# Two-layer trunk with windowed attention, Fourier mixing and gated merges

A Trainium2 kernel in Tile, and a series of changes to it. Each change is traced through the code, then its result is given.

The kernel runs two layers over three 512-token chunks (one prompt chunk, two sample chunks), with activations kept transposed in SBUF and intermediate results in DRAM tiles such as `GU`, `FX` and `K`. Most fp32 matmul operands are split into a rounded high part by the scalar engine and a remainder by the vector or GpSimd engine. The tensor engine then mostly forms three products per pair, and `Pair` uses a seven-product block scheme for the two sample chunks. The phases are Python generators: `run` advances a main generator and, at a given start and rate, an auxiliary one, which fixes the code order. Tile orders engines and DMAs by the accesses traced in that code order, and slots of a tag are reused once all accessors of the old tile are done.

## The inputs

The reference program's inputs, by name, type and shape:

~~~text
x_prompt: float32 [1, 512, 1024]
x_sample: float32 [1, 1024, 1024]
p_prompt: float32 [2, 1, 512, 256]
p_sample: float32 [2, 1, 1024, 256]
ln1: float32 [2, 1024]
w_in: float32 [2, 1024, 4352]
sink: float32 [2, 8]
w_fmix: float32 [2, 4, 128, 128]
w_ao: float32 [2, 512, 1024]
w_fo: float32 [2, 512, 1024]
w_out: float32 [2, 1024, 1024]
w_pe: float32 [2, 256, 1024]
ln_pg: float32 [2, 1024]
w_pg: float32 [2, 1024, 1024]
ln_f: float32 [1024]
~~~

## The kernel

This version passes the check below.

~~~python
import math
from contextlib import ExitStack
import numpy as np
import concourse.bass as bass
import concourse.tile as tile
from concourse import mybir
from concourse._compat import with_exitstack
F32 = mybir.dt.float32
F32R = mybir.dt.float32r
I32 = mybir.dt.int32
AF = mybir.ActivationFunctionType
ALU = mybir.AluOpType
PSUM = bass.MemoryType.PSUM
DRAM = bass.MemoryType.DRAM
P = 128
D = 1024
KD = D // P
DEPTH = 2
T = 512
SEQS = ((0, 512, (0,)), (1, 1024, (1, 2)))
CHUNK_SEQ = (0, 1, 1)
CHUNK_POS = (0, 0, 512)
NCH = 3
EPS = 1e-6
MT_K, MT_V, MT_Q, MT_GA, MT_U, MT_GF, MT_G = 0, 1, 2, 6, 10, 14, 18
NMT = 34
PAIR = (1, 2)
BUFS = dict(act=45, wt=0, scr=16, tiny=12, stat=20)
PS_BUFS = dict(mm=3, sc=2, o=1, misc=2)
@with_exitstack
def trunk(ctx: ExitStack, tc: tile.TileContext, x, p, w_in, w_af, w_out, w_pe, w_pg, w_fm,
          ln, sink, rope, ident, mask, dftc, tab0, tab1, alt, y):
    nc = tc.nc
    V, S, G, PE, SY = nc.vector, nc.scalar, nc.gpsimd, nc.tensor, nc.sync
    cpool = ctx.enter_context(tc.tile_pool(name="const", bufs=1))
    sb = ctx.enter_context(tc.tile_pool(name="sb", bufs=1))
    ps = ctx.enter_context(tc.tile_pool(name="ps", bufs=1, space=PSUM))
    dr = ctx.enter_context(tc.tile_pool(name="dr", bufs=1, space=DRAM))
    count, turn = [0], [0]
    def nm(s):
        count[0] += 1
        return f"{s}{count[0]}"
    def sbt(shape, dt, tag, bufs=None):
        return sb.tile(shape, dt, tag=tag, name=nm(tag), bufs=bufs or BUFS[tag])
    def scr():
        return sbt([P, T], F32, "scr")
    def big(shape, dt=F32):
        return sbt(shape, dt, "act")
    def wt(shape, dt=F32):
        return sbt(shape, dt, "act")
    def pst(tag):
        return ps.tile([P, T], F32, tag=tag, name=nm(tag), bufs=PS_BUFS[tag])
    def any_ps():
        turn[0] += 1
        return pst(("mm", "sc", "mm", "sc", "mm", "o")[turn[0] % 6])
    def mm_ps():
        return pst("mm")
    def dram(shape, name):
        return dr.tile(shape, F32, tag=name, name=name)
    def f(t):
        return t.bitcast(F32)
    def hi_lo(hi, lo, src, lo_eng):
        S.copy(hi, src)
        lo_eng.tensor_tensor(lo, src, f(hi), op=ALU.subtract)
    def halves(src, lo_eng):
        t = big([P, 2, T], F32R)
        hi_lo(t[:, 0, :], t[:, 1, :], src, lo_eng)
        return t
    def mm3_steps(out, ws, xs, each):
        n = len(ws)
        for i, ((wh, wl), (xh, xl)) in enumerate(zip(ws, xs)):
            PE.matmul(out, wh, xh, start=i == 0, stop=False)
            PE.matmul(out, wh, xl, start=False, stop=False)
            PE.matmul(out, wl, xh, start=False, stop=i == n - 1)
            if (i + 1) % each == 0 and i + 1 < n:
                yield
    def mm3(out, ws, xs):
        for _ in mm3_steps(out, ws, xs, len(ws)):
            pass
    def const(src, shape, name):
        t = cpool.tile(shape, F32, tag=name, name=name)
        SY.dma_start(t, src)
        return t
    ln_sb = const(ln, [P, 5, KD], "ln_sb")
    mean_sb = cpool.tile([P, 1], F32, tag="mean_sb", name="mean_sb")
    V.memset(mean_sb, 1.0 / D)
    ident_sb = cpool.tile([P, P], F32, tag="ident_sb", name="ident_sb")
    mask_sb = cpool.tile([P, 3 * P], F32, tag="mask_sb", name="mask_sb")
    sink_sb = cpool.tile([P, DEPTH, 8], F32, tag="sink_sb", name="sink_sb")
    nsink_sb = cpool.tile([P, DEPTH, 8], F32, tag="nsink_sb", name="nsink_sb")
    dftc_sb = cpool.tile([P, 2, 2, P], F32R, tag="dftc_sb", name="dftc_sb")
    alt_sb = cpool.tile([P, 2], F32R, tag="alt_sb", name="alt_sb")
    def late_constants():
        SY.dma_start(mask_sb, mask)
        SY.dma_start(sink_sb, sink.partition_broadcast(P))
        V.tensor_scalar_mul(nsink_sb, sink_sb, -1.0)
        raw = big([P, 2, P])
        SY.dma_start(raw, dftc)
        hi_lo(dftc_sb[:, :, 0, :], dftc_sb[:, :, 1, :], raw, V)
        raw = big([P, 2])
        SY.dma_start(raw, alt)
        V.tensor_copy(alt_sb, raw)
    H = [dram([KD, P, T], f"h{c}") for c in range(NCH)]
    Q = [dram([P, 8, T], f"q{c}") for c in range(NCH)]
    K = [dram([P, 2, 2, s[1]], f"k{s[0]}") for s in SEQS]
    VV = [dram([s[1] // P, P, 2 * P], f"v{s[0]}") for s in SEQS]
    U = [dram([4, P, s[1]], f"u{s[0]}") for s in SEQS]
    GU = [dram([8, P, T], f"gu{c}") for c in range(NCH)]
    GT = [dram([2 * KD, P, T], f"gt{c}") for c in range(NCH)]
    FX = [dram([P, 8, T], f"fx{c}") for c in range(NCH)]
    CW = dram([P, 2, 2, 4 * P], "cw")
    TAB = [dram([P, 4, 2, s[1] // 512, s[1] // 4], f"tab{s[0]}") for s in SEQS]
    PL = [[dram([KD, P, T], f"pl{l}{c}") for c in range(NCH)] for l in range(DEPTH)]
    class Weights:
        def __init__(self, sources, engs):
            self.sources, self.engs, self.raw, self.w, self.at = sources, engs, {}, {}, 0
        def load(self, i):
            if i < len(self.sources):
                self.raw[i] = wt([P, KD, P])
                for r in (slice(0, 4), slice(4, 8)):
                    SY.dma_start(self.raw[i][:, r], self.sources[i][:, r])
        def split(self, i):
            if i < len(self.sources):
                self.w[i] = []
                for r, eng in zip((slice(0, 4), slice(4, 8)), self.engs):
                    t = wt([P, 2, 4, P], F32R)
                    hi_lo(t[:, 0], t[:, 1], self.raw[i][:, r], eng)
                    self.w[i] += [(t[:, 0, k, :], t[:, 1, k, :]) for k in range(4)]
        def start(self):
            self.load(0)
            self.load(1)
            yield
            self.split(0)
        def get(self):
            i = self.at
            self.at += 1
            self.load(i + 2)
            self.split(i + 1)
            return self.w.pop(i)
    class Pair:
        ORDER = ("A11", "S2", "S1", "S3", "A12", "A22", "S4")
        def __init__(self, sources):
            self.sources, self.a, self.w = sources, {}, {}
        def load(self, p):
            if 2 * p < len(self.sources):
                r0, r1 = wt([P, KD, P]), wt([P, KD, P])
                SY.dma_start(r0, self.sources[2 * p])
                SY.dma_start(r1, self.sources[2 * p + 1])
                self.a[p] = dict(A11=r0[:, :4], A12=r0[:, 4:], A21=r1[:, :4], A22=r1[:, 4:])
        def prepare(self, n):
            for b in range(len(self.w), min(n + 1, 7 * (len(self.sources) // 2))):
                p, i = divmod(b, 7)
                a, name = self.a[p], self.ORDER[i]
                if name == "S2":
                    a["S1"], a["S2"] = sbt([P, 4, P], F32, "scr"), sbt([P, 4, P], F32, "scr")
                    G.tensor_tensor(a["S1"], a["A21"], a["A22"], op=ALU.add)
                    G.tensor_tensor(a["S2"], a["S1"], a["A11"], op=ALU.subtract)
                elif name == "S3":
                    a["S3"] = sbt([P, 4, P], F32, "scr")
                    G.tensor_tensor(a["S3"], a["A11"], a["A21"], op=ALU.subtract)
                elif name == "S4":
                    a["S4"] = a["S2"]
                    G.tensor_tensor(a["S4"], a["A12"], a["S2"], op=ALU.subtract)
                t = wt([P, 2, 4, P], F32R)
                hi_lo(t[:, 0], t[:, 1], a[name], V if i % 2 else G)
                self.w[b] = [(t[:, 0, k, :], t[:, 1, k, :]) for k in range(4)]
        def steps(self, p, x, finish, lead):
            a, b, c = pst("mm"), pst("mm"), pst("mm")
            def product(i, bank, xs, first):
                if i == 2:
                    self.load(p + 1)
                self.prepare(7 * p + i + lead)
                for k, ((wh, wl), (xh, xl)) in enumerate(zip(self.w[7 * p + i], x[xs])):
                    for n, (w, v) in enumerate(((wh, xh), (wh, xl), (wl, xh))):
                        PE.matmul(bank, w, v, start=first and k == 0 and n == 0, stop=k == 3 and n == 2,
                                  skip_group_check=True)
                    if k == 1:
                        yield
            yield from product(0, a, "B11", True)
            s1 = scr()
            S.copy(s1, a)
            yield
            yield from product(1, b, "T2", True)
            q = scr()
            V.tensor_tensor(q, b, s1, op=ALU.add)
            yield
            yield from product(2, c, "T1", True)
            yield
            yield from product(3, b, "T3", False)
            v = scr()
            V.tensor_tensor(v, b, s1, op=ALU.add)
            yield
            yield from product(4, a, "B21", False)
            finish(0, 0, a, False)
            V.tensor_tensor(v, c, v, op=ALU.add)
            finish(1, 1, v, True)
            yield
            yield from product(5, b, "T4", False)
            V.tensor_tensor(s1, b, s1, op=ALU.add)
            finish(1, 0, s1, True)
            yield
            yield from product(6, c, "B22", False)
            V.tensor_tensor(q, c, q, op=ALU.add)
            finish(0, 1, q, True)
            yield
    late = []
    def after(n, fn):
        late.append([n, fn])
    def tick():
        due = [e for e in late if e[0] <= 1]
        late[:] = [e for e in late if e[0] > 1]
        for e in late:
            e[0] -= 1
        for _, fn in due:
            fn()
    def split(h, gain, k):
        t = big([P, 2, T], F32R)
        g = ln_sb[:, gain, k : k + 1]
        S.activation(t[:, 0, :], h, AF.Copy, scale=g)
        V.scalar_tensor_tensor(t[:, 1, :], h, g, f(t[:, 0, :]), op0=ALU.mult, op1=ALU.subtract)
        return t[:, 0, :], t[:, 1, :]
    class Norm:
        def __init__(self):
            self.acc = None
        def add(self, h, eng=G):
            if self.acc is None:
                self.acc = scr()
                S.activation(self.acc, h, AF.Square)
            else:
                sq = scr()
                S.activation(sq, h, AF.Square)
                eng.tensor_tensor(self.acc, self.acc, sq, op=ALU.add)
        def stats(self):
            st = pst("misc")
            for j in range(4):
                PE.matmul(st[:, j : j + 1], self.acc[:, j * P : (j + 1) * P], mean_sb, start=True, stop=True)
            v, r, z = (sbt([P, 4], F32, "tiny") for _ in range(3))
            V.tensor_scalar(v, st[:, 0:4], EPS, None, op0=ALU.add)
            V.tensor_scalar(r.bitcast(I32), v.bitcast(I32), 1, None, op0=ALU.arith_shift_right)
            V.tensor_scalar(r.bitcast(I32), r.bitcast(I32), -1.0, float(0x5F3759DF), op0=ALU.mult, op1=ALU.add)
            for _ in range(3):
                V.scalar_tensor_tensor(z, r, -0.5, r, op0=ALU.mult, op1=ALU.mult)
                V.tensor_tensor(z, z, v, op=ALU.mult)
                V.scalar_tensor_tensor(r, z, 1.5, r, op0=ALU.add, op1=ALU.mult)
            self.r = r
        def scale(self):
            rb_ps, r = pst("misc"), self.r
            for j in range(4):
                PE.transpose(rb_ps[:, j * P : (j + 1) * P], r[:, j : j + 1].to_broadcast([P, P]), ident_sb)
            rb = scr()
            V.tensor_copy(rb, rb_ps)
            return rb
    def normed(h, k, gain, rb):
        V.scalar_tensor_tensor(h, h, ln_sb[:, gain, k : k + 1], rb, op0=ALU.mult, op1=ALU.mult)
    def two(t):
        return t[:, 0, :], t[:, 1, :]
    def pair_parts(x, b11, b12, b21, b22):
        t1, t2 = scr(), scr()
        x["B11"].append(two(halves(b11, V)))
        V.tensor_tensor(t1, b12, b11, op=ALU.subtract)
        V.tensor_tensor(t2, b22, t1, op=ALU.subtract)
        x["T2"].append(two(halves(t2, V)))
        x["T1"].append(two(halves(t1, V)))
        V.tensor_tensor(b12, b22, b12, op=ALU.subtract)
        x["T3"].append(two(halves(b12, V)))
        x["B21"].append(two(halves(b21, V)))
        V.tensor_tensor(b21, b21, t2, op=ALU.subtract)
        x["T4"].append(two(halves(b21, V)))
        x["B22"].append(two(halves(b22, V)))
    def pair_normed(x, gain, rbs, tile, rows):
        for k in rows:
            hs = [[tile(i, kk) for i in range(2)] for kk in (k, k + 4)]
            for j in range(2):
                for i in range(2):
                    normed(hs[j][i], k + 4 * j, gain, rbs[i])
            yield
            pair_parts(x, hs[0][0], hs[0][1], hs[1][0], hs[1][1])
            yield
    class Projection:
        def __init__(self, l, chunks):
            self.rope = {}
            for i in range(2):
                for c in chunks:
                    self.rope[c, i] = big([P, 2, T])
                    at = slice(CHUNK_POS[c], CHUNK_POS[c] + T)
                    SY.dma_start(self.rope[c, i], rope[i, :, :, at].rearrange("i p t -> p i t"))
        def roped(self, out, c, i):
            a, b = scr(), scr()
            V.tensor_tensor(a, out, self.rope[c, i][:, 0, :], op=ALU.mult)
            V.stream_shuffle(b, out, [j ^ 8 if i else j ^ 1 for j in range(32)])
            G.tensor_tensor(b, b, self.rope[c, i][:, 1, :], op=ALU.mult)
            V.tensor_tensor(a, a, b, op=ALU.add)
            return halves(a, V)
        def transposed(self, a, c):
            s, pos = CHUNK_SEQ[c], CHUNK_POS[c]
            tp = pst("misc")
            for j in range(4):
                PE.transpose(tp[:, j * P : (j + 1) * P], a[:, j * P : (j + 1) * P], ident_sb)
            t = big([P, 4, 4, 64], F32R)
            tv = tp.rearrange("p (j h d) -> p j h d", j=4, h=2)
            S.copy(t[:, :, 0:4:3, :], tv)
            V.tensor_tensor(t[:, :, 1:3, :], tv, f(t[:, :, 0:4:3, :]), op=ALU.subtract)
            SY.dma_start(VV[s][pos // P : pos // P + 4].rearrange("j p d -> p j d"),
                         f(t).rearrange("p j h d -> p j (h d)"))
        def finish(self, m, c, out, in_sbuf):
            s, pos = CHUNK_SEQ[c], CHUNK_POS[c]
            def copied():
                if in_sbuf:
                    return out
                a = scr()
                S.copy(a, out)
                return a
            if m == MT_K:
                t = self.roped(out, c, 0)
                for r in (0, 64):
                    for kv in range(2):
                        SY.dma_start(K[s][r : r + 64, kv, :, pos : pos + T], f(t)[64 * kv : 64 * kv + 64])
            elif m == MT_V:
                a = copied()
                after(1, lambda: self.transposed(a, c))
            elif m < MT_GA:
                t = self.roped(out, c, 1) if m == MT_Q else halves(out, V)
                for i in range(2):
                    r = 64 * i + 16 * (m - MT_Q)
                    SY.dma_start(Q[c][r : r + 16].rearrange("d h t -> (d h) t"), f(t)[:, i, :])
            elif MT_U <= m < MT_GF:
                SY.dma_start(U[s][m - MT_U, :, pos : pos + T], copied())
            elif m < MT_G:
                b = scr()
                S.activation(b, out, AF.Tanh, scale=0.5)
                V.scalar_tensor_tensor(b, b, 1.0, out, op0=ALU.add, op1=ALU.mult)
                SY.dma_start(GU[c][m - MT_GA if m < MT_U else 4 + m - MT_GF], b)
            else:
                a = out if in_sbuf else scr()
                S.activation(a, out, AF.Tanh, scale=0.5)
                SY.dma_start(GT[c][m - MT_G], a)
    def first_prompt(parts):
        us, n = [], Norm()
        for k in range(0, KD, 2):
            us.append(big([P, 2, T]))
            SY.dma_start(us[-1], x[0, k : k + 2].rearrange("k p t -> p k t"))
        yield
        for k in range(KD):
            n.add(us[k // 2][:, k % 2, :], V)
            yield
        n.stats()
        yield
        yield from prompt_normed(parts, 0, n, us)
    def prompt_normed(parts, l, n, hs):
        if l:
            n.stats()
            yield
            yield
        rb = n.scale()
        yield
        for k in range(KD):
            h = hs[k // 2][:, k % 2, :]
            normed(h, k, l, rb)
            parts.append(two(halves(h, V)))
            yield
    def project_prompt(l, parts, ws, following):
        p = Projection(l, (0,))
        for m in range(NMT):
            if m >= NMT - 3:
                next(following, None)
            w, out = ws.get(), mm_ps()
            yield from mm3_steps(out, w, parts, 2)
            tick()
            p.finish(m, 0, out, False)
            yield
    def project_pair(l, x, ws, following):
        p = Projection(l, PAIR)
        for m in range(0, NMT, 2):
            for n, _ in enumerate(ws.steps(m // 2, x, lambda i, j, out, sb: p.finish(m + i, PAIR[j], out, sb),
                                           3 if m < MT_GA else 2)):
                if m == NMT - 2 and n % 7 == 3:
                    next(following, None)
                tick()
                yield
    def mixed(c, tiles, parts):
        ts = []
        for k in tiles:
            ts.append(scr())
            SY.dma_start(ts[-1], FX[c][:, k, :])
            yield
            if len(ts) == 3:
                parts[c].append(two(halves(ts.pop(0), V)))
        for t in ts:
            parts[c].append(two(halves(t, V)))
            yield
    def merge(l, chunks, parts, ws, bank, groups):
        last = l == DEPTH - 1
        merged = {c: [] for c in chunks}
        outs = {c: [] for c in chunks}
        for m in range(KD):
            w = ws.get()
            for c in chunks:
                ga, gf = scr(), scr()
                SY.dma_start(ga, GT[c][2 * m])
                SY.dma_start(gf, GT[c][2 * m + 1])
                ao, fo = bank(), bank()
                mm3(ao, w[:4], parts[c][:4])
                tick()
                yield
                mm3(fo, w[4:], parts[c][4:])
                V.scalar_tensor_tensor(ga, ga, 1.0, ao, op0=ALU.add, op1=ALU.mult)
                V.scalar_tensor_tensor(gf, gf, 1.0, fo, op0=ALU.add, op1=ALU.mult)
                if len(chunks) == 1:
                    G.tensor_tensor(gf, ga, gf, op=ALU.add)
                    outs[c].append(two(halves(gf, V)))
                else:
                    if m % 2 == 0:
                        merged[c].append(big([P, 2, T]))
                    G.tensor_tensor(merged[c][-1][:, m % 2, :], ga, gf, op=ALU.add)
                yield
        if len(chunks) > 1:
            for c in chunks:
                outs[c] = [two(halves(merged[c][k // 2][:, k % 2, :], V)) for k in range(KD)]
        hs, norm, rb = {c: [] for c in chunks}, {c: Norm() for c in chunks}, {}
        for m in range(KD):
            w = ws.get()
            for c in chunks:
                out = bank()
                old = scr()
                SY.dma_start(old, x[c, m] if l == 0 else H[c][m])
                yield from mm3_steps(out, w, outs[c], 4)
                tick()
                if m % 2 == 0:
                    hs[c].append(big([P, 2, T]))
                h = hs[c][-1][:, m % 2, :]
                V.scalar_tensor_tensor(h, out, 0.25, old, op0=ALU.mult, op1=ALU.add)
                norm[c].add(h)
                yield
        parts = {c: [split(hs[c][k // 2][:, k % 2, :], 2 + l, k) for k in range(KD)] for c in chunks}
        norm2, norm = norm, {c: Norm() for c in chunks}
        def finish(m, c, out):
            if m == 0:
                rb[c] = norm2[c].scale()
            pl, a = scr(), scr()
            SY.dma_start(pl, PL[l][c][m])
            V.tensor_tensor(a, out, rb[c], op=ALU.mult)
            S.activation(a, a, AF.Tanh, scale=0.5)
            V.scalar_tensor_tensor(a, a, 1.0, pl, op0=ALU.add, op1=ALU.mult)
            h = hs[c][m // 2][:, m % 2, :]
            V.scalar_tensor_tensor(h, a, 0.5, h, op0=ALU.mult, op1=ALU.add)
            norm[c].add(h, V if m > 3 else G)
            if not last:
                SY.dma_start(H[c][m], h)
        def result(c):
            r = norm[c].scale()
            for m in range(KD):
                o, h, g = scr(), hs[c][m // 2][:, m % 2, :], ln_sb[:, 4, m : m + 1]
                if m % 3 == 2:
                    S.activation(h, h, AF.Copy, scale=g)
                    G.tensor_tensor(o, h, r, op=ALU.mult)
                else:
                    V.scalar_tensor_tensor(o, h, g, r, op0=ALU.mult, op1=ALU.mult)
                SY.dma_start(y[c, m], o)
        for group in groups:
            for m in range(KD):
                w = ws.get()
                for c in group:
                    out = bank()
                    yield from mm3_steps(out, w, parts[c], 4)
                    tick()
                    if m == 0:
                        norm2[c].stats()
                        after(min(2, len(group)), lambda c=c, out=out: finish(0, c, out))
                    else:
                        finish(m, c, out)
                    yield
            if last:
                for c in group:
                    after(1, norm[c].stats)
                    after(4, lambda c=c: result(c))
        done.append((hs, norm))
    def embed(l):
        def load(c):
            raw = big([P, 2, T])
            SY.dma_start(raw, p[l, c].rearrange("k p t -> p k t"))
            return raw
        ws, raws = {}, []
        for k in range(2):
            raws.append(big([P, 2, T]))
            SY.dma_start(raws[-1], w_pe[l, k].rearrange("p (i d) -> p i d", i=2))
            if k == 0:
                raw = load(0)
        yield
        for i in range(2):
            for k in range(2):
                ws[k, i] = halves(raws[k][:, i, :], V if k else G)
                if i + k == 0:
                    ts = [halves(raw[:, j, :], V) for j in range(2)]
        yield
        for c in range(NCH):
            if c:
                ts = [halves(raw[:, k, :], V) for k in range(2)]
            parts = [two(t) for t in ts]
            if c + 1 < NCH:
                raw = load(c + 1)
            yield
            for m in range(KD):
                o = slice(m % 4 * P, m % 4 * P + P)
                out = pst("mm")
                mm3(out, [(ws[k, m // 4][:, 0, o], ws[k, m // 4][:, 1, o]) for k in range(2)], parts)
                a = scr()
                S.copy(a, out)
                S.dma_start(PL[l][c][m], a)
                yield
    def attention(l, chunks, slim):
        units = [(c, b, kv) for c in chunks for b in range(4) for kv in range(2)]
        blocks = {}
        lo, up = slice(0, 64), slice(64, 128)
        def window(c, b):
            qb, n_blocks = CHUNK_POS[c] // P + b, SEQS[CHUNK_SEQ[c]][1] // P
            return qb, max(qb - 1, 0), min(qb + 2, n_blocks)
        def load(u):
            c, b, kv = units[u]
            s, (qb, k0, k1) = CHUNK_SEQ[c], window(c, b)
            if kv == 0:
                blocks[c, b] = {}
            q = sbt([P, 4, P], F32R, "scr")
            SY.dma_start(f(q), Q[c][:, 4 * kv : 4 * kv + 4, b * P : (b + 1) * P])
            kw = big([P, 2, (k1 - k0) * P], F32R)
            SY.dma_start(f(kw), K[s][:, kv, :, k0 * P : k1 * P])
            blocks[c, b][kv] = dict(kw=kw, q=q)
            if kv == 0:
                vw = big([P, k1 - k0, 2 * P], F32R)
                SY.dma_start(f(vw), VV[s][k0:k1].rearrange("j p d -> p j d"))
                blocks[c, b]["vw"] = vw
        def scores(u):
            c, b, kv = units[u]
            qb, k0, k1 = window(c, b)
            W = (k1 - k0) * P
            msk = mask_sb[:, (k0 - qb + 1) * P : (k1 - qb + 1) * P]
            q, kw = blocks[c, b][kv]["q"], blocks[c, b][kv]["kw"]
            mx, nmx, rs, es, rd = (sbt([P, 4], F32, "stat") for _ in range(5))
            probs = []
            for i in range(4):
                head = 4 * kv + i
                sc = pst("sc")
                for j in range(2):
                    PE.matmul(sc[:, :W], q[:, i, :], kw[:, j, :], start=j == 0, stop=j == 1)
                if i % 2 == 0:
                    t = big([P, 2, W])
                pr, e = t[:, i % 2, :], slice(i, i + 1)
                probs.append(pr)
                V.tensor_tensor_reduce(out=pr, in0=sc[:, :W], in1=msk, scale=1.0, scalar=-3.0e38,
                                       op0=ALU.add, op1=ALU.max, accum_out=mx[:, e])
                V.scalar_tensor_tensor(nmx[:, e], mx[:, e], -0.125, nsink_sb[:, l, head : head + 1],
                                       op0=ALU.mult, op1=ALU.min)
                S.activation(pr, pr, AF.Exp, bias=nmx[:, e], scale=0.125, accum_out=rs[:, e])
                if i % 2:
                    yield
            V.tensor_tensor(es, sink_sb[:, l, 4 * kv : 4 * kv + 4], nmx, op=ALU.add)
            S.activation(es, es, AF.Exp)
            V.tensor_tensor(rd, rs, es, op=ALU.add)
            V.reciprocal(rd, rd)
            for i, pr in enumerate(probs):
                S.activation(pr, pr, AF.Copy, scale=rd[:, i : i + 1])
            blocks[c, b][kv]["probs"] = probs
        def values(u):
            c, b, kv = units[u]
            _, k0, k1 = window(c, b)
            nk, vw, probs = k1 - k0, blocks[c, b]["vw"], blocks[c, b][kv]["probs"]
            o = pst("o")
            if kv == 0:
                gate, a2 = scr(), scr()
                SY.dma_start(gate.rearrange("p (i t) -> p i t", i=4),
                             GU[c][0:4, :, b * P : (b + 1) * P].rearrange("i p t -> p i t"))
                blocks[c, b].update(gate=gate, a2=a2)
            gate, a2 = blocks[c, b]["gate"], blocks[c, b]["a2"]
            ts = []
            for kt in range(nk + 1):
                if kt < nk:
                    tp = pst("misc")
                    for i in range(4):
                        PE.transpose(tp[:, i * P : (i + 1) * P], probs[i][:, kt * P : (kt + 1) * P], ident_sb)
                    ts.append(halves(tp, V))
                    yield
                if kt:
                    for j in range(2):
                        PE.matmul(o, vw[:, kt - 1, kv * P : (kv + 1) * P], ts[kt - 1][:, j, :],
                                  start=kt == 1 and j == 0, stop=kt == nk and j == 1)
                    yield
            yield
            a, (main, rest) = scr(), ((lo, up), (up, lo))[kv]
            S.copy(a[main, :], o[rest, :])
            V.tensor_tensor(a2[main, :], o[main, :], a[main, :], op=ALU.add)
            if kv == 1:
                yield
                G.tensor_tensor(a2, a2, gate, op=ALU.mult)
                SY.dma_start(FX[c][:, 0:4, b * P : (b + 1) * P], a2.rearrange("p (i t) -> p i t", i=4))
        load(0)
        yield
        if slim:
            for u in range(len(units)):
                yield from scores(u)
                if u + 1 < len(units):
                    load(u + 1)
                for _ in range(4):
                    yield
                yield from values(u)
            return
        for u in range(len(units)):
            if u + 1 < len(units):
                load(u + 1)
            yield from scores(u)
            if u:
                yield from values(u - 1)
        yield
        yield from values(len(units) - 1)
    def fourier(l, s):
        n_tok, chunks = SEQS[s][1], SEQS[s][2]
        half, quart = n_tok // 2, n_tok // 4
        n = n_tok // 512
        norm, tabs = 1.0 / math.sqrt(n_tok * P), (tab0, tab1)
        def tile(shape, dt=F32):
            return sbt(shape, dt, "scr" if s == 0 else "act")
        def load(g):
            u = tile([P, n_tok])
            SY.dma_start(u, U[s][g])
            return u
        def fold(u):
            uf = tile([P, 2, half])
            G.tensor_tensor(uf[:, 0, 1:half], u[:, 1:half], u[:, n_tok - 1 : half : -1], op=ALU.add)
            V.tensor_tensor(uf[:, 1, 1:half], u[:, 1:half], u[:, n_tok - 1 : half : -1], op=ALU.subtract)
            V.tensor_copy(uf[:, 0, 0:1], u[:, 0:1])
            V.memset(uf[:, 1, 0:1], 0.0)
            us = []
            for i in range(2):
                t = tile([P, 2, half], F32R)
                hi_lo(t[:, 0, :], t[:, 1, :], uf[:, i, :], V)
                us.append((t[:, 0, :], t[:, 1, :]))
            um = sbt([P, 2, 2], F32R, "tiny")
            S.copy(um[:, 0, :], u[:, half : half + 2])
            V.tensor_tensor(um[:, 1, :], u[:, half : half + 2], f(um[:, 0, :]), op=ALU.subtract)
            return us, um
        cw = [big([P, 2, 4 * P], F32R) for _ in range(2)]
        if s == 0:
            wraw = scr()
            SY.dma_start(wraw.rearrange("p (g d) -> p g d", g=4), w_fm[l])
        else:
            for i in range(2):
                SY.dma_start(f(cw[i]), CW[:, i])
        u = load(0)
        if s == 0:
            t = big([P, 4, 2, n, quart], F32R)
            tab = [t[:, i] for i in range(4)]
        else:
            tab = [big([P, 2, n, quart], F32R) for _ in range(4)]
        if l == 0:
            raws = [tile([P, 2, n, quart]) for _ in range(2)]
            for i, raw in enumerate(raws):
                SY.dma_start(raw, tabs[s][:, 2 * i : 2 * i + 2])
        else:
            for i in range(4):
                SY.dma_start(f(tab[i]), TAB[s][:, i])
        yield
        yield
        folded = fold(u)
        if s == 0:
            wt = halves(wraw, V)
            for i in range(2):
                pm = pst("misc")
                mm3(pm, [(dftc_sb[:, i, 0, :], dftc_sb[:, i, 1, :])], [(wt[:, 0, :], wt[:, 1, :])])
                hi_lo(cw[i][:, 0, :], cw[i][:, 1, :], pm, V)
                SY.dma_start(CW[:, i], f(cw[i]))
                yield
        if l == 0:
            for i in range(4):
                hi_lo(tab[i][:, 0], tab[i][:, 1], raws[i // 2][:, i % 2], G)
                SY.dma_start(TAB[s][:, i], f(tab[i]))
        yield
        for g in range(4):
            gs = slice(g * P, (g + 1) * P)
            us, um = folded
            if g < 3:
                u = load(g + 1)
            ab = []
            for i in range(2):
                a = scr()[:, : 2 * n * P]
                for par in range(2):
                    pm = pst(("misc", "o", "misc")[(2 * i + par) % 3])
                    for t in range(n):
                        j, lo = 2 * t * P, 2 * t * P + par
                        uh, ul = (z[:, lo : lo + 2 * P - 1 : 2] for z in us[i])
                        PE.matmul(pm[:, j : j + 2 * P], uh, cw[i][:, :, gs], start=True, stop=False)
                        PE.matmul(pm[:, j : j + P], ul, cw[i][:, 0, gs], start=False, stop=True)
                    pv = pm[:, : 2 * n * P].rearrange("p (t h d) -> p t h d", t=n, h=2)
                    av = a[:, par * n * P : (par + 1) * n * P].rearrange("p (t d) -> p t d", t=n)
                    S.copy(av, pv[:, :, 1])
                    V.tensor_tensor(av, av, pv[:, :, 0], op=ALU.add)
                yield
                t = tile([P, 2, 2 * n * P], F32R)
                hi_lo(t[:, 0, :], t[:, 1, :], a, V)
                ab.append(t)
                yield
            pm = pst("o")
            mm3(pm[:, 0:2], [(cw[0][:, 0, gs], cw[0][:, 1, gs])], [(um[:, 0, :], um[:, 1, :])])
            am = sbt([P, 2], F32, "tiny")
            V.tensor_scalar_mul(am[:, 0:1], pm[:, 0:1], norm)
            V.tensor_scalar_mul(am[:, 1:2], pm[:, 0:1], -norm)
            yield
            gus = []
            for c in chunks:
                gus.append(scr())
                SY.dma_start(gus[-1], GU[c][4 + g])
            if g < 3:
                folded = fold(u)
            yield
            acc = [pst("sc"), pst("sc"), pst("misc"), pst("misc")]
            for i in range(4):
                a, par = ab[i // 2], i % 2
                wx = [(a[:, 0, (par * n + t) * P :][:, :P], a[:, 1, (par * n + t) * P :][:, :P]) for t in range(n)]
                mm3(acc[i][:, :quart], wx, [(tab[i][:, 0, t, :], tab[i][:, 1, t, :]) for t in range(n)])
                if i == 0:
                    for t in range(n):
                        for j in range(2):
                            PE.matmul(acc[0][:, quart : quart + 2], wx[t][j], alt_sb,
                                      start=t == 0 and j == 0, stop=t == n - 1 and j == 1)
                yield
            po_sb = tile([P, 3, quart + 1])
            pe_sb, s1, s2 = (po_sb[:, i, :] for i in range(3))
            qo_sb = tile([P, 3, quart])
            qe_sb, t1, t2 = (qo_sb[:, i, :] for i in range(3))
            S.activation(pe_sb[:, 0:quart:2], acc[0][:, 0:quart:2], AF.Identity, bias=am[:, 0:1])
            S.activation(pe_sb[:, quart:], acc[0][:, quart : quart + 1], AF.Identity, bias=am[:, 0:1], scale=norm)
            S.activation(pe_sb[:, 1::2], acc[0][:, 1:quart:2], AF.Identity, bias=am[:, 1:2])
            S.copy(qe_sb, acc[2][:, :quart])
            V.tensor_tensor(s1[:, :quart], pe_sb[:, :quart], acc[1][:, :quart], op=ALU.add)
            V.tensor_tensor(s2[:, :quart], pe_sb[:, :quart], acc[1][:, :quart], op=ALU.subtract)
            V.tensor_copy(s1[:, quart:], pe_sb[:, quart:])
            V.tensor_tensor(t1, qe_sb, acc[3][:, :quart], op=ALU.add)
            V.tensor_tensor(t2, qe_sb, acc[3][:, :quart], op=ALU.subtract)
            o = tile([P, n_tok])
            V.tensor_copy(o[:, 0:1], s1[:, 0:1])
            V.tensor_tensor(o[:, 1 : quart + 1], s1[:, 1:], t1, op=ALU.subtract)
            G.tensor_tensor(o[:, 3 * quart :], s1[:, quart:0:-1], t1[:, ::-1], op=ALU.add)
            V.tensor_tensor(o[:, quart + 1 : half], s2[:, quart - 1 : 0 : -1], t2[:, quart - 2 :: -1], op=ALU.add)
            V.tensor_copy(o[:, half : half + 1], s2[:, 0:1])
            G.tensor_tensor(o[:, half + 1 : 3 * quart], s2[:, 1:quart], t2[:, : quart - 1], op=ALU.subtract)
            yield
            for i, c in enumerate(chunks):
                gu = gus[i]
                oc = o[:, i * T : (i + 1) * T]
                G.tensor_tensor(gu, gu, oc, op=ALU.mult)
                SY.dma_start(FX[c][:, 4 + g, :], gu)
            yield
    def chain(*gens):
        for g in gens:
            yield from g
    def run(main, others):
        n, due = 0, 0.0
        aux, start, rate = others.pop(0) if others else (iter(()), 0, 0.0)
        for _ in main:
            n += 1
            if others and n == others[0][1]:
                for _ in aux:
                    pass
                aux, start, rate = others.pop(0)
            if n >= start:
                due += rate
                while due >= 1.0:
                    due -= 1.0
                    next(aux, None)
        for _ in aux:
            pass
    done = []
    def first_pair(xs):
        us, ns = {}, [Norm(), Norm()]
        for k in range(0, KD, 2):
            for i, c in enumerate(PAIR):
                u = big([P, 2, T])
                SY.dma_start(u, x[c, k : k + 2].rearrange("k p t -> p k t"))
                us[i, k], us[i, k + 1] = u[:, 0, :], u[:, 1, :]
        yield
        for k in range(KD):
            for i in range(2):
                ns[i].add(us[i, k], V if (k + i) % 2 else G)
            yield
        yield from pair_scaled(xs, 0, ns, lambda i, k: us[i, k])
    def pair_scaled(xs, l, ns, tile):
        for n in ns:
            n.stats()
        yield
        rbs.extend(n.scale() for n in ns)
        yield
        tiles.append(tile)
    def pair_made(xs, l, rows):
        yield from pair_normed(xs, l, rbs, tiles[-1], rows)
    def streams(l):
        last = l == DEPTH - 1
        tail = [w_af[l, m] for m in range(KD)] + [w_out[l, m] for m in range(KD)]
        gate = [w_pg[l, m] for m in range(KD)]
        return tail + gate + tail + (gate + gate if last else gate)
    def w_ins(l):
        return [w_in[l, m] for m in range(NMT)]
    SY.dma_start(ident_sb, ident)
    parts, tiles, rbs = [], [], []
    first = first_prompt(parts)
    run(embed(0), [(first, 1, 0.7)])
    late_constants()
    ws = Weights(w_ins(0), (G, V))
    for _ in ws.start():
        pass
    for l in range(DEPTH):
        last = l == DEPTH - 1
        xs = {n: [] for n in ("B11", "T2", "T1", "T3", "B21", "T4", "B22")}
        rbs.clear()
        if l == 0:
            make = first_pair(xs)
        else:
            make = pair_scaled(xs, l, [norm[c] for c in PAIR], lambda i, k: hs[PAIR[i]][k // 2][:, k % 2, :])
        pairs = Pair(w_ins(l))
        def first_weights():
            pairs.load(0)
            yield
            pairs.prepare(0)
            yield
            pairs.prepare(1)
        run(project_prompt(l, parts, ws, first_weights()), [
            (make, 8, 0.4),
            (chain(pair_made(xs, l, range(2)), attention(l, (0,), False), fourier(l, 0),
                   pair_made(xs, l, range(2, 3))), 4 * MT_U, 2.1),
        ])
        for _ in pair_made(xs, l, range(3, 4)):
            pass
        ws = Weights(streams(l) + ([] if last else w_ins(l + 1)), (G, G))
        fx = {c: [] for c in range(NCH)}
        run(project_pair(l, xs, pairs, ws.start()), [
            (chain(attention(l, PAIR, True), mixed(0, range(8), fx)), 14 * 5, 1.4),
        ])
        pe = iter(()) if last else embed(l + 1)
        run(merge(l, (0,), fx, ws, mm_ps, ((0,),)), [
            (chain(fourier(l, 1), mixed(1, range(8), fx), (next(pe, None) for _ in range(2)), mixed(2, range(8), fx)),
             1, 1.9),
        ])
        hs, norm = done.pop()
        parts = []
        aux = []
        if not last:
            aux = [(prompt_normed(parts, l + 1, norm[0], hs[0]), 2 * 2 * KD, 0.4)]
            run(pe, [])
        run(merge(l, PAIR, fx, ws, any_ps, ((1,), (2,)) if last else (PAIR,)), aux)
        hs, norm = done.pop()
    while late:
        tick()
def _constants():
    f32 = np.float32
    inv = (f32(500000.0) ** (-np.arange(0, 16, 2, dtype=f32) / f32(16))).astype(f32)
    ang = np.arange(1024, dtype=f32)[:, None] * inv[None, :]
    cos, sin = np.cos(ang.astype(np.float64)).T, np.sin(ang.astype(np.float64)).T
    rope = np.zeros((2, 2, P, 1024), np.float64)
    rope[:, 0] = 1.0
    for r in range(16):
        sign = 1.0 if r % 2 else -1.0
        for rows, j in (((r, 64 + r), 0), (slice(8 * r, 8 * r + 8), 1)):
            rope[j, 0, rows], rope[j, 1, rows] = cos[r // 2], sign * sin[r // 2]
    i = np.arange(P)
    mask = np.zeros((P, 3, P), f32)
    mask[:, 0] = np.where(i[None, :] >= i[:, None], 0.0, -1e30)
    mask[:, 2] = np.where(i[None, :] <= i[:, None], 0.0, -1e30)
    def cs(a, n, scale):
        a = a % n
        w = 2.0 * np.pi * a / n
        c = np.where((4 * a) % n == 0, np.round(np.cos(w)), np.cos(w))
        s = np.where((4 * a) % n == 0, np.round(np.sin(w)), np.sin(w))
        return c * scale, s * scale
    dftc = np.stack(cs(np.outer(i, i), P, 1.0), 1).astype(f32)
    def table(n_tok):
        n, quart = n_tok // 512, n_tok // 4
        out = np.zeros((P, 4, n, quart), np.float64)
        scale = 1.0 / math.sqrt(n_tok * P)
        for par in range(2):
            for t in range(n):
                j = 2 * (t * P + i) + par
                out[:, par, t] = cs(np.outer(j, np.arange(quart)), n_tok, scale)[0]
                out[:, 2 + par, t] = cs(np.outer(j, np.arange(1, quart + 1)), n_tok, scale)[1]
        return out.astype(f32)
    alt = np.stack([np.where(i % 2 == 0, 1.0, -1.0), np.zeros(P)], 1)
    return dict(
        rope=rope.astype(f32), ident=np.eye(P, dtype=f32), mask=mask.reshape(P, 3 * P), dftc=dftc,
        tab0=table(512), tab1=table(1024), alt=alt.astype(f32),
    )
def _columns():
    heads = [h for i in range(4) for h in (i, 4 + i)]
    perm = np.concatenate([np.arange(h * 64, h * 64 + 64) for h in heads])
    q, k, v, ga, uf, gf, mga, mgf = (int(z) for z in np.cumsum([0, 512, 128, 128, 512, 512, 512, 1024]))
    r = np.arange
    order = np.concatenate([np.arange(16).reshape(2, 8).T.ravel(), np.arange(16, 64)])
    k_cols = np.concatenate([k + order, k + 64 + order])
    q_cols = q + (order[:, None] + 64 * r(8)[None, :]).ravel()
    cols = [k_cols, v + r(128), q_cols, ga + perm, uf + r(512), gf + r(512)]
    for m in range(8):
        cols += [mga + m * 128 + r(128), mgf + m * 128 + r(128)]
    return np.concatenate(cols), perm
def kernel(**inputs):
    import concourse.bacc as bacc
    from concourse.bass_utils import run_bass_kernel_spmd
    a = {k: np.asarray(v) for k, v in inputs.items()}
    cols, perm = _columns()
    def chunks(prompt, sample):
        t = np.concatenate([prompt, sample], axis=-2)
        t = t.reshape(*t.shape[:-2], NCH, T, t.shape[-1] // P, P)
        return np.ascontiguousarray(np.moveaxis(t, -3, -1))
    def tiles(w):
        d, k, m = w.shape
        return np.ascontiguousarray(w.reshape(d, k // P, P, m // P, P).transpose(0, 3, 2, 1, 4))
    arrays = dict(
        x=chunks(a["x_prompt"][0], a["x_sample"][0]),
        p=chunks(a["p_prompt"][:, 0], a["p_sample"][:, 0]),
        w_in=tiles(a["w_in"][:, :, cols]),
        w_af=tiles(np.concatenate([a["w_ao"][:, perm], a["w_fo"]], axis=1)),
        w_out=tiles(a["w_out"]), w_pe=a["w_pe"].reshape(DEPTH, 2, P, D), w_pg=tiles(a["w_pg"]),
        w_fm=np.ascontiguousarray(a["w_fmix"].transpose(0, 2, 1, 3)),
        ln=np.ascontiguousarray(np.stack([a["ln1"][0], a["ln1"][1], a["ln_pg"][0], a["ln_pg"][1], a["ln_f"]])
                                .reshape(5, KD, P).transpose(2, 0, 1)),
        sink=a["sink"],
        **_constants(),
    )
    nc = bacc.Bacc("TRN2", target_bir_lowering=False, num_devices=1, dynamic_dma_scratch_size=256)
    args = {}
    for name, v in arrays.items():
        args[name] = nc.dram_tensor(f"in_{name}", v.shape, mybir.dt.from_np(v.dtype), kind="ExternalInput").ap()
    args["y"] = nc.dram_tensor("out_y", (NCH, KD, P, T), F32, kind="ExternalOutput").ap()
    with tile.TileContext(nc, schedule_with_timeline_sim=True) as tc:
        trunk(tc, **args)
    r = run_bass_kernel_spmd(nc, [{f"in_{k}": v for k, v in arrays.items()}], core_ids=[0])
    out = np.asarray(r.results[0]["out_y"])
    out = np.ascontiguousarray(np.moveaxis(out, -1, 1)).reshape(NCH * T, D)
    return out[None, :T], out[None, T:]
~~~

## The check

Each version is built for the chip and then run in the instruction-level simulator with its race detector on. The run must end, and the outputs must be finite and agree with the reference within bounds. A version can fail by a data race (a PSUM bank conflict among them), a semaphore race, a deadlock, NaN or inf, wrong values, a read of memory that it has not written, or a refusal by the build. The simulator fills memory that was never written with NaN and refuses most reads of bytes that still belong to an earlier tile. Tile gives a tile its slot at its first write; tiles of one tag take their slots in the order in which the code first writes them, while other ready work may be reordered; a deadlock over slots is found when the kernel is built.

## Change 1, to the kernel above

~~~diff
--- before.py
+++ after.py
@@ -25,7 +25,7 @@
 MT_K, MT_V, MT_Q, MT_GA, MT_U, MT_GF, MT_G = 0, 1, 2, 6, 10, 14, 18
 NMT = 34
 PAIR = (1, 2)
-BUFS = dict(act=45, wt=0, scr=16, tiny=12, stat=20)
+BUFS = dict(act=37, wt=8, scr=16, tiny=12, stat=20)
 PS_BUFS = dict(mm=3, sc=2, o=1, misc=2)
 @with_exitstack
 def trunk(ctx: ExitStack, tc: tile.TileContext, x, p, w_in, w_af, w_out, w_pe, w_pg, w_fm,
@@ -47,7 +47,7 @@
     def big(shape, dt=F32):
         return sbt(shape, dt, "act")
     def wt(shape, dt=F32):
-        return sbt(shape, dt, "act")
+        return sbt(shape, dt, "wt")
     def pst(tag):
         return ps.tile([P, T], F32, tag=tag, name=nm(tag), bufs=PS_BUFS[tag])
     def any_ps():
@@ -821,15 +821,15 @@
             pairs.prepare(1)
         run(project_prompt(l, parts, ws, first_weights()), [
             (make, 8, 0.4),
-            (chain(pair_made(xs, l, range(2)), attention(l, (0,), False), fourier(l, 0),
-                   pair_made(xs, l, range(2, 3))), 4 * MT_U, 2.1),
+            (chain(pair_made(xs, l, range(2)), attention(l, (0,), True), fourier(l, 0),
+                   pair_made(xs, l, range(2, 3))), 4 * MT_GA + 8, 1.9),
         ])
         for _ in pair_made(xs, l, range(3, 4)):
             pass
         ws = Weights(streams(l) + ([] if last else w_ins(l + 1)), (G, G))
         fx = {c: [] for c in range(NCH)}
         run(project_pair(l, xs, pairs, ws.start()), [
-            (chain(attention(l, PAIR, True), mixed(0, range(8), fx)), 14 * 5, 1.4),
+            (chain(attention(l, PAIR, True), mixed(0, range(8), fx)), 14 * 5, 1.6),
         ])
         pe = iter(()) if last else embed(l + 1)
         run(merge(l, (0,), fx, ws, mm_ps, ((0,),)), [
~~~

The change moves weight tiles from `act` (45 to 37 slots) into an eight-slot tag `wt`, makes prompt `attention` slim, and starts and paces its chain earlier and differently, raising the pair run's rate too. Two things are to be checked: whether every `GU[0]` row that `values` reads has been written earlier in code order, and whether eight `wt` slots cover the live tiles of `Weights` and `Pair`.

In `project_prompt` each `m` has four yields, three in `mm3_steps(out, w, parts, 2)` and one after `p.finish(m, 0, out, False)`. Row 3 of `GU[0]` is stored by `finish` for `m` = 9, between yields 39 and 40. The chain starts at `4 * MT_GA + 8` = 32 with 0.6 left in `due`, so by yield 38 it has had 0.6 + 7 × 1.9 = 13.9, thirteen steps. `pair_made` takes four, `load(0)` one, `scores(0)` two, the pauses four; the twelfth enters `values(0)`, whose DMA reads `GU[c][0:4, :, b * P : (b + 1) * P]`. At yield 36 ten steps have run, so rows 0 to 2 are stored and row 3 is not. A read is ordered only after writes that precede it in code order, so `gate` takes NaN from row 3.

In `wt`, `Pair` at product 2 with `lead` 3 holds four split tiles and the raw tiles of `p` and `p + 1`: eight. `Weights` holds six, eight with `pairs.load(0)`. The slots suffice, so the unwritten row is reached.

Verdict: it produces NaN or inf.

Result: the version produced NaN or inf.

~~~text
NonfiniteError: gu0_88 has 16384 nan elements, 25%
~~~

## Change 2, to the kernel above

~~~diff
--- before.py
+++ after.py
@@ -25,7 +25,7 @@
 MT_K, MT_V, MT_Q, MT_GA, MT_U, MT_GF, MT_G = 0, 1, 2, 6, 10, 14, 18
 NMT = 34
 PAIR = (1, 2)
-BUFS = dict(act=45, wt=0, scr=16, tiny=12, stat=20)
+BUFS = dict(act=37, wt=8, scr=16, tiny=12, stat=20)
 PS_BUFS = dict(mm=3, sc=2, o=1, misc=2)
 @with_exitstack
 def trunk(ctx: ExitStack, tc: tile.TileContext, x, p, w_in, w_af, w_out, w_pe, w_pg, w_fm,
@@ -47,7 +47,7 @@
     def big(shape, dt=F32):
         return sbt(shape, dt, "act")
     def wt(shape, dt=F32):
-        return sbt(shape, dt, "act")
+        return sbt(shape, dt, "wt")
     def pst(tag):
         return ps.tile([P, T], F32, tag=tag, name=nm(tag), bufs=PS_BUFS[tag])
     def any_ps():
@@ -424,7 +424,6 @@
                 old = scr()
                 SY.dma_start(old, x[c, m] if l == 0 else H[c][m])
                 yield from mm3_steps(out, w, outs[c], 4)
-                tick()
                 if m % 2 == 0:
                     hs[c].append(big([P, 2, T]))
                 h = hs[c][-1][:, m % 2, :]
@@ -447,6 +446,7 @@
             if not last:
                 SY.dma_start(H[c][m], h)
         def result(c):
+            norm[c].stats()
             r = norm[c].scale()
             for m in range(KD):
                 o, h, g = scr(), hs[c][m // 2][:, m % 2, :], ln_sb[:, 4, m : m + 1]
@@ -471,8 +471,7 @@
                     yield
             if last:
                 for c in group:
-                    after(1, norm[c].stats)
-                    after(4, lambda c=c: result(c))
+                    result(c)
         done.append((hs, norm))
     def embed(l):
         def load(c):
@@ -483,23 +482,20 @@
         for k in range(2):
             raws.append(big([P, 2, T]))
             SY.dma_start(raws[-1], w_pe[l, k].rearrange("p (i d) -> p i d", i=2))
-            if k == 0:
-                raw = load(0)
-        yield
-        for i in range(2):
-            for k in range(2):
-                ws[k, i] = halves(raws[k][:, i, :], V if k else G)
-                if i + k == 0:
-                    ts = [halves(raw[:, j, :], V) for j in range(2)]
+        raw = load(0)
+        yield
+        yield
+        for k in range(2):
+            for i in range(2):
+                ws[k, i] = halves(raws[k][:, i, :], G)
         yield
         for c in range(NCH):
-            if c:
-                ts = [halves(raw[:, k, :], V) for k in range(2)]
-            parts = [two(t) for t in ts]
-            if c + 1 < NCH:
-                raw = load(c + 1)
+            ts = [halves(raw[:, k, :], V) for k in range(2)]
+            parts = [(t[:, 0, :], t[:, 1, :]) for t in ts]
             yield
             for m in range(KD):
+                if m == 4 and c + 1 < NCH:
+                    raw = load(c + 1)
                 o = slice(m % 4 * P, m % 4 * P + P)
                 out = pst("mm")
                 mm3(out, [(ws[k, m // 4][:, 0, o], ws[k, m // 4][:, 1, o]) for k in range(2)], parts)
@@ -821,7 +817,7 @@
             pairs.prepare(1)
         run(project_prompt(l, parts, ws, first_weights()), [
             (make, 8, 0.4),
-            (chain(pair_made(xs, l, range(2)), attention(l, (0,), False), fourier(l, 0),
+            (chain(pair_made(xs, l, range(2)), attention(l, (0,), True), fourier(l, 0),
                    pair_made(xs, l, range(2, 3))), 4 * MT_U, 2.1),
         ])
         for _ in pair_made(xs, l, range(3, 4)):
@@ -829,7 +825,7 @@
         ws = Weights(streams(l) + ([] if last else w_ins(l + 1)), (G, G))
         fx = {c: [] for c in range(NCH)}
         run(project_pair(l, xs, pairs, ws.start()), [
-            (chain(attention(l, PAIR, True), mixed(0, range(8), fx)), 14 * 5, 1.4),
+            (chain(attention(l, PAIR, True), mixed(0, range(8), fx)), 14 * 5, 1.6),
         ])
         pe = iter(()) if last else embed(l + 1)
         run(merge(l, (0,), fx, ws, mm_ps, ((0,),)), [
~~~

The change gives weights their own eight `wt` slots, makes prompt `attention` slim, reorders `embed`, drops one `tick()` in `merge`, and calls `result` directly. Two things are to be checked: whether every deferred `finish(0, ...)` still runs before `rb[c]` and `norm[c]` are used, and whether the `wt` and `act` slots are always freed without needing a later first write of the same tag.

Ticks remain in `merge` after the `ao` product and after each gate product. At `m == 0` a one-chunk group queues `finish(0, c, out)` with count 1; the tick at `m` = 1 runs it before `finish(m, c, out)` reads `rb[c]`. For `PAIR` the count is 2: chunk 1's entry falls to 1 at chunk 2's tick and runs at chunk 1's next one, and chunk 2's entry runs one tick later, ahead of its own `m` = 1. So `late` is empty in the loop that lost its tick, and `result(c)` comes after all eight `norm[c].add`.

`Weights.get` has six live `wt` tiles: two splits each for `i` and `i + 1`, and two raws. `pairs.load(0)` makes eight. `Pair` with `lead` 3 peaks at product 2: four splits, four raws, eight. In `act`, the prompt run holds eight `parts`, 14 `xs`, four pair inputs and seven of slim `attention`: 33. Later 28 `xs` tiles meet the same seven or eight of `mixed`: 36 of 37. `embed` holds three beside 16 `fx` tiles and twelve of `merge`: 31. Every other tile's last reader stands earlier, so each first write finds a slot.

Verdict: it passes the check.

Result: the version passed the check.

## Change 3, to the kernel above

~~~diff
--- before.py
+++ after.py
@@ -25,7 +25,7 @@
 MT_K, MT_V, MT_Q, MT_GA, MT_U, MT_GF, MT_G = 0, 1, 2, 6, 10, 14, 18
 NMT = 34
 PAIR = (1, 2)
-BUFS = dict(act=45, wt=0, scr=16, tiny=12, stat=20)
+BUFS = dict(act=37, wt=8, scr=16, tiny=12, stat=20)
 PS_BUFS = dict(mm=3, sc=2, o=1, misc=2)
 @with_exitstack
 def trunk(ctx: ExitStack, tc: tile.TileContext, x, p, w_in, w_af, w_out, w_pe, w_pg, w_fm,
@@ -47,7 +47,7 @@
     def big(shape, dt=F32):
         return sbt(shape, dt, "act")
     def wt(shape, dt=F32):
-        return sbt(shape, dt, "act")
+        return sbt(shape, dt, "wt")
     def pst(tag):
         return ps.tile([P, T], F32, tag=tag, name=nm(tag), bufs=PS_BUFS[tag])
     def any_ps():
@@ -629,7 +629,7 @@
             V.memset(uf[:, 1, 0:1], 0.0)
             us = []
             for i in range(2):
-                t = tile([P, 2, half], F32R)
+                t = big([P, 2, half], F32R)
                 hi_lo(t[:, 0, :], t[:, 1, :], uf[:, i, :], V)
                 us.append((t[:, 0, :], t[:, 1, :]))
             um = sbt([P, 2, 2], F32R, "tiny")
@@ -638,7 +638,7 @@
             return us, um
         cw = [big([P, 2, 4 * P], F32R) for _ in range(2)]
         if s == 0:
-            wraw = scr()
+            wraw = big([P, 4 * P])
             SY.dma_start(wraw.rearrange("p (g d) -> p g d", g=4), w_fm[l])
         else:
             for i in range(2):
@@ -650,7 +650,7 @@
         else:
             tab = [big([P, 2, n, quart], F32R) for _ in range(4)]
         if l == 0:
-            raws = [tile([P, 2, n, quart]) for _ in range(2)]
+            raws = [big([P, 2, n, quart]) for _ in range(2)]
             for i, raw in enumerate(raws):
                 SY.dma_start(raw, tabs[s][:, 2 * i : 2 * i + 2])
         else:
@@ -692,7 +692,7 @@
                     S.copy(av, pv[:, :, 1])
                     V.tensor_tensor(av, av, pv[:, :, 0], op=ALU.add)
                 yield
-                t = tile([P, 2, 2 * n * P], F32R)
+                t = big([P, 2, 2 * n * P], F32R)
                 hi_lo(t[:, 0, :], t[:, 1, :], a, V)
                 ab.append(t)
                 yield
@@ -821,7 +821,7 @@
             pairs.prepare(1)
         run(project_prompt(l, parts, ws, first_weights()), [
             (make, 8, 0.4),
-            (chain(pair_made(xs, l, range(2)), attention(l, (0,), False), fourier(l, 0),
+            (chain(pair_made(xs, l, range(2)), attention(l, (0,), True), fourier(l, 0),
                    pair_made(xs, l, range(2, 3))), 4 * MT_U, 2.1),
         ])
         for _ in pair_made(xs, l, range(3, 4)):
@@ -829,7 +829,7 @@
         ws = Weights(streams(l) + ([] if last else w_ins(l + 1)), (G, G))
         fx = {c: [] for c in range(NCH)}
         run(project_pair(l, xs, pairs, ws.start()), [
-            (chain(attention(l, PAIR, True), mixed(0, range(8), fx)), 14 * 5, 1.4),
+            (chain(attention(l, PAIR, True), mixed(0, range(8), fx)), 14 * 5, 1.6),
         ])
         pe = iter(()) if last else embed(l + 1)
         run(merge(l, (0,), fx, ws, mm_ps, ((0,),)), [
~~~

The change splits weights into eight `wt` slots, leaves `act` 37, makes prompt `attention` slim, and moves several prompt `fourier` tiles from `scr` to `act`. Two things are to be checked: whether 37 `act` slots hold those tiles beside `parts`, `xs` and the undrained pair inputs, and whether eight `wt` slots hold the raw and split tiles of `Pair` and `Weights` together.

When prompt `fourier` begins, `act` holds eight `parts`, 14 `xs` tiles from rows 0 and 1, and four pair inputs still needed for rows 2 and 3: 26. Its own tiles are two `cw`, one table tile, `wraw` and its halves, two `raws` and two `us`, nine even if all overlap: 35. Inside the `g` loop they are two `cw`, one table, two `us` and two `ab`, because `folded = fold(u)` follows the last matmul on the old `us`. Row 2 then gives 8 + 4 + 21 = 33. `finish` takes `act` tiles only for `m` below 6, and the chain starts at yield 40. Later, 28 `xs` tiles and eight from `mixed` make 36. All fit in 37.

In `wt`, `Weights` at `m` = 31 has splits 31 and 32 (four tiles) and raws 32 and 33, with two raws from `pairs.load(0)`: eight. `Pair` with `lead` 3 reaches four splits and four raws at product 2: eight. Both equal the slot count, and older tiles have only earlier readers.

Verdict: it passes the check.

Result: the version passed the check.

## Change 4, to the kernel above

~~~diff
--- before.py
+++ after.py
@@ -25,7 +25,7 @@
 MT_K, MT_V, MT_Q, MT_GA, MT_U, MT_GF, MT_G = 0, 1, 2, 6, 10, 14, 18
 NMT = 34
 PAIR = (1, 2)
-BUFS = dict(act=45, wt=0, scr=16, tiny=12, stat=20)
+BUFS = dict(act=37, wt=8, scr=16, tiny=12, stat=20)
 PS_BUFS = dict(mm=3, sc=2, o=1, misc=2)
 @with_exitstack
 def trunk(ctx: ExitStack, tc: tile.TileContext, x, p, w_in, w_af, w_out, w_pe, w_pg, w_fm,
@@ -47,7 +47,7 @@
     def big(shape, dt=F32):
         return sbt(shape, dt, "act")
     def wt(shape, dt=F32):
-        return sbt(shape, dt, "act")
+        return sbt(shape, dt, "wt")
     def pst(tag):
         return ps.tile([P, T], F32, tag=tag, name=nm(tag), bufs=PS_BUFS[tag])
     def any_ps():
@@ -821,7 +821,7 @@
             pairs.prepare(1)
         run(project_prompt(l, parts, ws, first_weights()), [
             (make, 8, 0.4),
-            (chain(pair_made(xs, l, range(2)), attention(l, (0,), False), fourier(l, 0),
+            (chain(pair_made(xs, l, range(2)), attention(l, (0,), True), fourier(l, 0),
                    pair_made(xs, l, range(2, 3))), 4 * MT_U, 2.1),
         ])
         for _ in pair_made(xs, l, range(3, 4)):
@@ -829,7 +829,7 @@
         ws = Weights(streams(l) + ([] if last else w_ins(l + 1)), (G, G))
         fx = {c: [] for c in range(NCH)}
         run(project_pair(l, xs, pairs, ws.start()), [
-            (chain(attention(l, PAIR, True), mixed(0, range(8), fx)), 14 * 5, 1.4),
+            (chain(attention(l, PAIR, True), mixed(0, range(8), fx)), 14 * 5, 1.6),
         ])
         pe = iter(()) if last else embed(l + 1)
         run(merge(l, (0,), fx, ws, mm_ps, ((0,),)), [
~~~

The change moves weight tiles from `act`, cut to 37 slots, into an eight-slot tag `wt`, makes prompt `attention` slim, and raises the pair run's rate to 1.6. Two things are to be checked: whether `Pair.load` and `Pair.prepare` can always get a `wt` slot from tiles whose last reader comes earlier, and whether 37 `act` slots cover the activations live across `attention`, `fourier` and `merge`.

At product 1 of a pair with `lead` 3, `prepare` has made splits up to index 4. At product 2 the live `wt` tiles are splits 2, 3 and 4 and `r0`, `r1`; `load(p + 1)` adds two and `prepare` adds split 5: eight. Split 5 is the last reader of `r1`, so product 3 needs seven. In the prompt run `Weights` has six, and `pairs.load(0)` at `m` = 31 makes eight. Every other tile's last reader stands earlier in the code, so a slot is always freed.

In `act` the prompt run holds eight `parts`, 14 `xs` and four pair inputs; slim `attention` adds a next key tile, two value windows, two probability tiles and two halves: 33. Prompt `fourier` adds four: 30. The pair run has 28 `xs` plus seven, or plus eight from `mixed`: 36. Prompt `merge` has 12, with 16 `fx` and six of `embed`: 34. The chain starts at yield 40, after `finish` for `m` = 9 stored the last `GU[0]` row that `values` reads.

Verdict: it passes the check.

Result: the version passed the check.

## Change 5, to the kernel above

~~~diff
--- before.py
+++ after.py
@@ -629,7 +629,7 @@
             V.memset(uf[:, 1, 0:1], 0.0)
             us = []
             for i in range(2):
-                t = tile([P, 2, half], F32R)
+                t = big([P, 2, half], F32R)
                 hi_lo(t[:, 0, :], t[:, 1, :], uf[:, i, :], V)
                 us.append((t[:, 0, :], t[:, 1, :]))
             um = sbt([P, 2, 2], F32R, "tiny")
@@ -638,7 +638,7 @@
             return us, um
         cw = [big([P, 2, 4 * P], F32R) for _ in range(2)]
         if s == 0:
-            wraw = scr()
+            wraw = big([P, 4 * P])
             SY.dma_start(wraw.rearrange("p (g d) -> p g d", g=4), w_fm[l])
         else:
             for i in range(2):
@@ -650,7 +650,7 @@
         else:
             tab = [big([P, 2, n, quart], F32R) for _ in range(4)]
         if l == 0:
-            raws = [tile([P, 2, n, quart]) for _ in range(2)]
+            raws = [big([P, 2, n, quart]) for _ in range(2)]
             for i, raw in enumerate(raws):
                 SY.dma_start(raw, tabs[s][:, 2 * i : 2 * i + 2])
         else:
@@ -692,7 +692,7 @@
                     S.copy(av, pv[:, :, 1])
                     V.tensor_tensor(av, av, pv[:, :, 0], op=ALU.add)
                 yield
-                t = tile([P, 2, 2 * n * P], F32R)
+                t = big([P, 2, 2 * n * P], F32R)
                 hi_lo(t[:, 0, :], t[:, 1, :], a, V)
                 ab.append(t)
                 yield
~~~

The change allocates the prompt `fourier` tiles for `us`, `wraw`, `raws` and `ab` from `act` instead of `scr`, leaving slot counts alone. Two things are to be checked: whether 45 `act` slots hold them beside `parts`, `xs`, the pair inputs and the weight tiles without a wait on a later first write, and whether each moved tile fits an `act` slot with the shape its readers slice.

When prompt `fourier` starts, `act` holds eight `parts`, 14 `xs` tiles and four pair inputs, 26. The moved tiles join two `cw`, one table tile and the halves of `wraw`: with one `wraw`, two `raws` and two `us` that is nine at most. In the `g` loop it is seven, because the new `us` are written after the old ones' last matmul. Weights add six, or eight once `pairs.load(0)` has run: 26 + 9 + 8 = 43. The pair run has 28 `xs`, eight from `mixed` and seven weight tiles, also 43. All stay within 45, and every other tile's last reader stands earlier in the code.

An `act` slot is 4096 bytes per partition, the size of `big([P, 2, T])`. For the prompt `half` is 256, `n` is 1 and `quart` is 128. `us` and `ab` need 2048 bytes, `raws` 1024. `wraw` is `[P, 4 * P]`, 512 columns as `scr()` gave, so `rearrange` with `g=4` and `halves` see the same shape. The last `ab` slice ends at column 256.

Verdict: it passes the check.

Result: the version passed the check.

## Change 6, on top of change 2

~~~diff
--- before.py
+++ after.py
@@ -25,7 +25,7 @@
 MT_K, MT_V, MT_Q, MT_GA, MT_U, MT_GF, MT_G = 0, 1, 2, 6, 10, 14, 18
 NMT = 34
 PAIR = (1, 2)
-BUFS = dict(act=37, wt=8, scr=16, tiny=12, stat=20)
+BUFS = dict(act=45, wt=0, scr=16, tiny=12, stat=20)
 PS_BUFS = dict(mm=3, sc=2, o=1, misc=2)
 @with_exitstack
 def trunk(ctx: ExitStack, tc: tile.TileContext, x, p, w_in, w_af, w_out, w_pe, w_pg, w_fm,
@@ -47,7 +47,7 @@
     def big(shape, dt=F32):
         return sbt(shape, dt, "act")
     def wt(shape, dt=F32):
-        return sbt(shape, dt, "wt")
+        return sbt(shape, dt, "act")
     def pst(tag):
         return ps.tile([P, T], F32, tag=tag, name=nm(tag), bufs=PS_BUFS[tag])
     def any_ps():
@@ -817,7 +817,7 @@
             pairs.prepare(1)
         run(project_prompt(l, parts, ws, first_weights()), [
             (make, 8, 0.4),
-            (chain(pair_made(xs, l, range(2)), attention(l, (0,), True), fourier(l, 0),
+            (chain(pair_made(xs, l, range(2)), attention(l, (0,), False), fourier(l, 0),
                    pair_made(xs, l, range(2, 3))), 4 * MT_U, 2.1),
         ])
         for _ in pair_made(xs, l, range(3, 4)):
@@ -825,7 +825,7 @@
         ws = Weights(streams(l) + ([] if last else w_ins(l + 1)), (G, G))
         fx = {c: [] for c in range(NCH)}
         run(project_pair(l, xs, pairs, ws.start()), [
-            (chain(attention(l, PAIR, True), mixed(0, range(8), fx)), 14 * 5, 1.6),
+            (chain(attention(l, PAIR, True), mixed(0, range(8), fx)), 14 * 5, 1.4),
         ])
         pe = iter(()) if last else embed(l + 1)
         run(merge(l, (0,), fx, ws, mm_ps, ((0,),)), [
~~~

The change returns weight tiles to a shared 45-slot `act`, restores non-slim prompt `attention` and the 1.4 rate, and keeps the reordered `embed` and direct `result`. Two things are to be checked: whether the `act` tiles `embed` holds between its steps leave enough slots for `merge`, `mixed` and `Weights`, and whether non-slim `attention` finds its `act` slots beside `parts`, `xs` and the weights.

The first `embed` step loads two `raws` and one `raw`; the second only yields, so three `act` tiles wait. `fourier(l, 1)` has 51 steps and, at 1.9 per yield, ends at yield 27 of `merge`, past its 16-yield first loop. From there `merge` holds twelve: eight `outs` or split `parts`, and four `hs`. With 16 `fx` tiles from `mixed` and six of `Weights` the sum is 12 + 16 + 3 + 6 = 37 of 45. When `run(pe, [])` continues, four `hs`, 16 `fx`, seven of `embed` and the prefetched weights stay below that.

Non-slim `attention` calls `load(u + 1)`, `scores(u)`, then `values(u - 1)`. During `values` it holds one key tile, two value windows, four probability tiles and two halves: nine. Beside it are eight `parts`, 14 `xs`, four pair inputs and six weight tiles, eight with `pairs.load(0)`: 43 at most. The pair run has 28 `xs`, eight of `mixed` and seven weights, 43. Each remaining tile's last reader stands earlier, so every first write gets a slot.

Verdict: it passes the check.

Result: the version passed the check.
